# A change to a kernel

A Trainium2 kernel in raw Bass. Each change is traced through the code before it is run; then its result is given, and at the end why.

## The inputs

From the reference program:

~~~python
D_MODEL = 1024
BATCH = 1
SEQ = 1024
DEPTH = 1
HEAD_DIM = 64
N_DIFF_HEADS = 4
DIFF_V_DIM = 2 * HEAD_DIM
N_FOX_HEADS = 8
DIFF_WIDTH = N_DIFF_HEADS * DIFF_V_DIM
FOX_WIDTH = N_FOX_HEADS * HEAD_DIM
MIX_WIDTH = DIFF_WIDTH + FOX_WIDTH
ROT_DIM = HEAD_DIM // 4
ROPE_THETA = 500000.0
Q_BLOCK = 128
DQ_W = N_DIFF_HEADS * 2 * HEAD_DIM
DK_W = N_DIFF_HEADS * 2 * HEAD_DIM
DV_W = DIFF_WIDTH
FQ_W = FOX_WIDTH
FK_W = FOX_WIDTH
FV_W = FOX_WIDTH
FF_W = N_FOX_HEADS
IN_WIDTH = DQ_W + DK_W + DV_W + FQ_W + FK_W + FV_W + FF_W
IN_SPLITS = [DQ_W, DQ_W + DK_W, DQ_W + DK_W + DV_W, DQ_W + DK_W + DV_W + FQ_W,
             DQ_W + DK_W + DV_W + FQ_W + FK_W, DQ_W + DK_W + DV_W + FQ_W + FK_W + FV_W]
N_EXPERTS = 32
TOP_K = 4
D_EXPERT = D_MODEL
SWIGLU_ALPHA = 1.702
SWIGLU_LIMIT = 7.0
MOE_BLOCK = 128
PLE_DIM = 256
NORM_EPS = 1e-5
kernel_name = "hymba_style_diff_fox_moe_block"
_drawn_inputs = setup_inputs
def setup_inputs(seed: int = 0) -> dict:
    key = jax.random.key(seed)
    ks = jax.random.split(key, 24)
    nrm = jax.random.normal
    L, D, E, I = DEPTH, D_MODEL, N_EXPERTS, D_EXPERT
    return {
        "x": nrm(ks[0], (BATCH, SEQ, D), jnp.float32),
        "p": nrm(ks[1], (L, BATCH, SEQ, PLE_DIM), jnp.float32),
        "positions": (jnp.arange(SEQ, dtype=jnp.int32)[None, :]
                      + jax.random.randint(ks[2], (BATCH, 1), 0, 4096, dtype=jnp.int32)),
        "g_attn": 1.0 + 0.02 * nrm(ks[3], (L, D), jnp.float32),
        "w_in": nrm(ks[4], (L, D, IN_WIDTH), jnp.float32) * D ** -0.5,
        "lambda_q1": 0.1 * nrm(ks[5], (L, HEAD_DIM), jnp.float32),
        "lambda_k1": 0.1 * nrm(ks[6], (L, HEAD_DIM), jnp.float32),
        "lambda_q2": 0.1 * nrm(ks[7], (L, HEAD_DIM), jnp.float32),
        "lambda_k2": 0.1 * nrm(ks[8], (L, HEAD_DIM), jnp.float32),
        "g_subln": 1.0 + 0.02 * nrm(ks[9], (L, DIFF_V_DIM), jnp.float32),
        "b_forget": 2.0 + 0.5 * nrm(ks[10], (L, N_FOX_HEADS), jnp.float32),
        "w_out": nrm(ks[11], (L, MIX_WIDTH, D), jnp.float32) * MIX_WIDTH ** -0.5,
        "g_moe": 1.0 + 0.02 * nrm(ks[12], (L, D), jnp.float32),
        "w_router": nrm(ks[13], (L, D, E), jnp.float32) * D ** -0.5,
        "b_router": 0.01 * nrm(ks[14], (L, E), jnp.float32),
        "w_e1": nrm(ks[15], (L, E, D, 2 * I), jnp.float32) * D ** -0.5,
        "b_e1": 0.01 * nrm(ks[16], (L, E, 2 * I), jnp.float32),
        "w_e2": nrm(ks[17], (L, E, I, D), jnp.float32) * I ** -0.5,
        "b_e2": 0.01 * nrm(ks[18], (L, E, D), jnp.float32),
        "g_ple": 1.0 + 0.02 * nrm(ks[19], (L, D), jnp.float32),
        "w_ple_gate": nrm(ks[20], (L, D, D), jnp.float32) * D ** -0.5,
        "w_ple_proj": nrm(ks[21], (L, PLE_DIM, D), jnp.float32) * PLE_DIM ** -0.5,
        "g_final": 1.0 + 0.02 * nrm(ks[22], (D,), jnp.float32),
    }
def setup_inputs(seed=0):
    import zlib
    import numpy as np
    out = dict(_drawn_inputs(seed))
    spreads = {}
    factors = {'lambda_q1': 32.06, 'b_e1': 8.0, 'b_e2': 8.0, 'g_ple': 45.312, 'g_final': 7.969}
    for name, (base, spread) in spreads.items():
        noise = np.random.default_rng([zlib.crc32(name.encode()), seed]).standard_normal(out[name].shape)
        drawn = base * np.exp(spread * noise) if base else spread * noise
        out[name] = __import__('jax').numpy.asarray(drawn.astype(out[name].dtype))
    for name, factor in factors.items():
        out[name] = (out[name] * factor).astype(out[name].dtype)
    return out
~~~

## The kernel

This version passes the check below. Parts that the changes do not touch are left out, as marked.

~~~python
from contextlib import ExitStack
import numpy as np
import concourse.bass as bass
from concourse import mybir
F32 = mybir.dt.float32
F32R = mybir.dt.float32r
I32 = mybir.dt.int32
U32 = mybir.dt.uint32
ALU = mybir.AluOpType
ACT = mybir.ActivationFunctionType
AX = mybir.AxisListType
ds = bass.ds
P = 128
D = 1024
T = 1024
KD = D // P
NT = T // P
# ... lines 18 to 25 left out
E_ = 32
TOPK = 4
# ... lines 28 to 32 left out
NPASS = (T * TOPK + E_ * (BR - 1)) // BR + 1
DQ0, DK0, DV0 = 0, 512, 1024
FQ0, FK0, FV0, FF0 = 1536, 2048, 2560, 3072
TWO_PI_1 = 6.28125
TWO_PI_2 = float(np.float32(2 * np.pi - 6.28125) // np.float32(2.0 ** -21) * 2.0 ** -21)
TWO_PI_3 = 2 * np.pi - 6.28125 - TWO_PI_2
PI_BELOW = 3.1415925
ROUND = 1.5 * 2.0 ** 23
class Steps:
    def __init__(self, eng, sem, start=0):
        self.eng, self.sem, self.start, self.n = eng, sem, start, 0
    def step(self, ins):
        self.n += 1
        ins.then_inc(self.sem, 1)
        self.eng.wait_ge(self.sem, self.start + self.n)
def settle(eng, sem):
    eng.sem_inc(sem("settled"), 1)
def phase_prepare(nc, dram, g, sem):
    with ExitStack() as ctx:
        def sb(name, shape, dt=F32):
            return ctx.enter_context(nc.sbuf_tensor(name, shape, dt))
        def ps(name, shape, dt=F32):
            return ctx.enter_context(nc.psum_tensor(name, shape, dt))
        x_in = [sb(f"x_in{j}", [P, D]) for j in range(2)]
        x_scaled = [sb(f"x_scaled{j}", [P, D]) for j in range(2)]
        squares = [sb(f"squares{j}", [P, D]) for j in range(2)]
        ssq = sb("ssq", [P, 2])
        rstd = sb("rstd", [P, 2])
# ... lines 61 to 69 stand in the diff
        lam_e = sb("lam_e", [P, 2])
        w_f = sb("w_f", [P, KD, N_FOX])
        b_f = sb("b_f", [N_FOX, 1])
        z = sb("z", [N_FOX, T])
        z_e = sb("z_e", [N_FOX, T])
        z_l = sb("z_l", [N_FOX, T])
        ones8 = sb("ones8", [N_FOX, T])
        turned = [ps(f"turned{j}", [P, KD, P]) for j in range(2)]
        z_ps = ps("z_ps", [N_FOX, T])
        xT, ident = g["xT"], g["ident"]
        block = ctx.enter_context(nc.Block())
        @block.sync
# ... lines 82 to 93 stand in the diff
                sp.dma_start(lam_in[:, n, :], dram[name][0].partition_broadcast(P)).then_inc(sem("a_lam"), 16)
            sp.dma_start(g["mask"][:, :], dram["c_mask"]).then_inc(sem("a_mask"), 16)
            sp.dma_start(g["rot"][:, :], dram["c_rot"]).then_inc(sem("a_rot"), 16)
            sp.dma_start(g["gain"][:, 0:1], dram["g_subln"]).then_inc(sem("a_gain"), 16)
            sp.wait_ge(sem("a_negc"), 1)
            sp.dma_start(dram["negc"], z_e[:, :]).then_inc(sem("a_out"), 16)
            sp.wait_ge(sem("a_out"), 16)
            sp.wait_ge(sem("a_mask"), 16)
            sp.wait_ge(sem("a_rot"), 16)
        @block.scalar
        def _(act):
            with act.Fori(0, NT // 2) as i:
                for j in range(2):
# ... lines 107 to 122 stand in the diff
            pool.wait_ge(sem("a_half"), 1)
            with pool.Fori(0, NT // 2) as i:
                for j in range(2):
                    pool.wait_ge(sem("a_mean"), 2 * i + j + 1)
                    nc.gpsimd.tensor_tensor(rstd[:, j:j + 1], rstd[:, j:j + 1], g["minus_half"][:, 0:1], ALU.pow).then_inc(sem("a_rstd"), 1)
        @block.tensor
        def _(pe):
            pe.wait_ge(sem("a_ident"), 16)
            with pe.Fori(0, NT // 2) as i:
                for j in range(2):
                    pe.wait_ge(sem("a_xs"), 2 * i + j + 1)
                    pe.wait_ge(sem("a_turned_free"), 2 * i + j + 1)
                    for k in range(KD):
                        ins = nc.tensor.transpose(turned[j][:, k, :], x_scaled[j][:, k * P:(k + 1) * P], ident[:, :])
                    ins.then_inc(sem("a_turned"), 1)
            pe.wait_ge(sem("a_turned_free"), NT + 2)
            pe.wait_ge(sem("a_wf"), 16)
            for h in range(2):
                for k in range(KD):
                    ins = nc.tensor.matmul(z_ps[:, h * 512:(h + 1) * 512], w_f[:, k, :],
                                           xT[:, k, h * 512:(h + 1) * 512], start=k == 0, stop=k == KD - 1)
            ins.then_inc(sem("a_zps"), 1)
        @block.vector
        def _(dve):
# ... lines 147 to 154 stand in the diff
                    dve.wait_ge(sem("a_rstd"), 2 * i + j + 1)
                    nc.vector.tensor_scalar(x_scaled[j][:, :], x_in[j][:, :], rstd[:, j:j + 1], None,
                                            ALU.mult).then_inc(sem("a_xs"), 1)
                    dve.wait_ge(sem("a_xs"), 2 * i + j + 1)
                    dve.sem_inc(sem("a_x_free"), 1)
                for j in range(2):
                    dve.wait_ge(sem("a_turned"), 2 * i + j + 1)
# ... lines 162 to 167 stand in the diff
            own.step(nc.vector.memset(ones8[:, :], 1.0))
            nc.vector.tensor_scalar(z[:, :], z_ps[:, :], b_f[:, 0:1], None, ALU.add).then_inc(sem("a_z"), 1)
            dve.wait_ge(sem("a_z"), 1)
            nc.vector.scalar_tensor_tensor(z_l[:, :], z[:, :], -1.0, z[:, :], ALU.mult, ALU.min).then_inc(sem("a_z"), 1)
            dve.wait_ge(sem("a_ze"), 1)
            nc.vector.tensor_scalar(z_e[:, :], z_e[:, :], 1.0, None, ALU.add).then_inc(sem("a_z"), 1)
            dve.wait_ge(sem("a_zl"), 1)
            own.step(nc.vector.tensor_scalar(z[:, :], z[:, :], 0.0, None, ALU.min))
            own.step(nc.vector.tensor_tensor(z_l[:, :], z_l[:, :], z[:, :], ALU.subtract))
            nc.vector.tensor_tensor_scan(z_e[:, :], ones8[:, :], z_l[:, :], 0.0, ALU.mult, ALU.add).then_inc(sem("a_negc"), 1)
            dve.wait_ge(sem("a_lam"), 64)
            for n in range(2):
                nc.vector.tensor_tensor_reduce(lam_junk[:, :], lam_in[:, 2 * n, :], lam_in[:, 2 * n + 1, :], 1.0, 0.0,
                                               ALU.mult, ALU.add, lam_s[:, n:n + 1]).then_inc(sem("a_lams"), 1)
                dve.wait_ge(sem("a_lams"), n + 1)
            dve.wait_ge(sem("a_lame"), 1)
            own.step(nc.vector.tensor_tensor(g["neg_lam"][:, :], lam_e[:, 1:2], lam_e[:, 0:1], ALU.subtract))
# ... lines 185 to 205 stand in the diff
    NH = 4
    with ExitStack() as ctx:
        def sb(name, shape, dt=F32):
            return ctx.enter_context(nc.sbuf_tensor(f"{tag}_{name}", shape, dt))
        def ps(name, shape, dt=F32):
            return ctx.enter_context(nc.psum_tensor(f"{tag}_{name}", shape, dt))
        def s(name):
            return sem(f"{tag}_{name}")
        w_qkv = [sb(f"w_qkv{j}", [P, 3, KD, P]) for j in range(2)]
        q_raw = sb("q_raw", [P, T])
        k_raw = sb("k_raw", [P, T])
        qT = sb("qT", [P, T]) if diff else q_raw
        kT = sb("kT", [P, T]) if diff else k_raw
        v = sb("v", [P, NT, P])
        prob = [[sb(f"prob{b}{m}", [P, T]) for m in range(2)] for b in range(2)]
# ... lines 221 to 227 left out
        if not diff:
            negc = [sb(f"negc{m}", [P, T]) for m in range(2)]
            negc_d = [sb(f"negc_d{m}", [P, NT, P]) for m in range(2)]
        score = [ps(f"score{m}", [P, T]) for m in range(2)]
# ... lines 232 to 237 left out
        wr = dram["w_in"][0].rearrange("(k p) n -> p k n", p=P)
        block = ctx.enter_context(nc.Block())
        @block.sync
        def _(sp):
            with sp.Fori(0, NH // 2) as i:
                for j in range(2):
                    sp.wait_ge(s("w_free"), 2 * i + j + 1)
                    for n, c0 in enumerate((q0, k0, v0)):
                        sp.dma_start(w_qkv[j][:, n, :, :], wr[:, :, ds((2 * i + j) * P + c0, P)]).then_inc(s(f"w{j}"), 16)
                    if diff:
                        share = NPASS * BR // NH
                        sp.wait_ge(s("zeros"), 1)
                        sp.dma_start(dram["y"][ds((2 * i + j) * share, share), :].rearrange("(n p) d -> p n d", p=P),
                                     zeros[:, :].unsqueeze(1).broadcast_to([P, share // P, D])).then_inc(s("cleared"), 16)
                    if not diff:
                        sp.wait_ge(s("negc_free"), 2 * i + j + 1)
                        for m in range(2):
                            sp.dma_start(negc[m][:, :], dram["negc"][ds((2 * i + j) * 2 + m, 1), :].broadcast_to([P, T])
# ... lines 256 to 259 left out
        def _(pe):
            pe.sem_inc(s("w_free"), 2)
            with pe.Fori(0, NH // 2) as i:
                for j in range(2):
# ... lines 264 to 272 left out
                    if diff:
                        for n, raw in enumerate((q_raw, k_raw)):
# ... lines 275 to 350 left out
        def _(act):
# ... lines 352 to 354 left out
            with act.Fori(0, NH // 2) as i:
                for j in range(2):
# ... lines 357 to 391 left out
                    out = mixT[:, ds(n_head + (0 if diff else N_DIFF), 1), :].rearrange("p a t -> p (a t)")
# ... lines 393 to 395 left out
        def _(pool):
            if diff:
                nc.gpsimd.memset(zeros[:, :], 0.0).then_inc(s("zeros"), 1)
                with pool.Fori(0, NH // 2) as i:
                    for j in range(2):
                        n_head = 2 * i + j
                        for n, (raw, to) in enumerate(((q_raw, qT), (k_raw, kT))):
                            pool.wait_ge(s("raw"), per_raw * n_head + n + 1)
                            nc.gpsimd.tensor_tensor(to[:, :], raw[:, :], g["cos"][:, :], ALU.mult).then_inc(s("cos"), 1)
                        pool.wait_ge(s("mean"), n_head + 1)
                        nc.gpsimd.tensor_tensor(o_ss[:, :], o_ss[:, :], g["minus_half"][:, :], ALU.pow).then_inc(s("rstd"), 1)
            else:
                pool.sem_inc(s("negc_free"), 1)
                with pool.Fori(0, NH // 2) as i:
                    for j in range(2):
                        n_head = 2 * i + j
                        for m in range(2):
                            pool.wait_ge(s("negc"), 32 * n_head + 32)
                            nc.gpsimd.tensor_tensor(negc_d[m][:, :, :], negc[m][:, :].rearrange("p (a t) -> p a t", t=P),
                                                    g["mask"][:, T - P:T].unsqueeze(1).broadcast_to([P, NT, P]),
                                                    ALU.add).then_inc(s("negc_d"), 1)
        @block.vector
        def _(dve):
# ... lines 419 to 421 left out
            with dve.Fori(0, NH // 2) as i:
                own = Steps(dve, s("dve"), i * per)
                for j in range(2):
                    n_head = 2 * i + j
                    if diff:
                        for n, to in enumerate((qT, kT)):
                            dve.wait_ge(s("rotated"), 2 * n_head + n + 1)
                            own.step(nc.vector.tensor_tensor(prob[0][n][:, :], score[n][:, :], g["sin"][:, :], ALU.mult))
                            dve.wait_ge(s("cos"), 2 * n_head + n + 1)
                            nc.vector.tensor_tensor(to[:, :], to[:, :], prob[0][n][:, :], ALU.add).then_inc(s("roped"), 1)
# ... lines 432 to 456 left out
                    for step in range(NT + 2):
                        if diff and 1 <= step <= NT:
                            normalise(step - 1)
                        if step < NT:
                            width = (step + 1) * P
                            for m in range(2):
# ... lines 463 to 468 left out
                                if diff:
                                    own.step(nc.vector.tensor_tensor_reduce(
                                        p[:, 0:width], score[m][:, 0:width], g["mask"][:, T - width:T], 1.0, 3 * NEG,
# ... lines 472 to 498 left out
                assert own.n == per, own.n
DVE_STEPS_DIFF = 2 * (2 + 3 * NT + 2 * NT + NT + 2)
DVE_STEPS_FOX = 2 * (2 * NT + 2 * (NT - 1) + 3 * NT)
def phase_route(nc, dram, g, sem):
    with ExitStack() as ctx:
        def sb(name, shape, dt=F32):
            return ctx.enter_context(nc.sbuf_tensor(f"c_{name}", shape, dt))
        def ps(name, shape, dt=F32):
            return ctx.enter_context(nc.psum_tensor(f"c_{name}", shape, dt))
        def s(name):
            return sem(f"c_{name}")
        w_out = sb("w_out", [P, KD, D])
        w_r = sb("w_r", [P, KD, E_])
        b_r = sb("b_r", [P, E_])
        g_moe = sb("g_moe", [P, D])
        before = sb("before", [P, P])
        ones = sb("ones", [P, P])
        tokens = sb("tokens", [P, NT], I32)
        zeros = sb("zeros", [P, E_ * T // P], I32)
# ... lines 518 to 526 left out
        squares = [sb(f"squares{j}", [P, D]) for j in range(2)]
        ssq = sb("ssq", [P, 2])
        rstd = sb("rstd", [P, 2])
        logits = sb("logits", [P, E_])
        top = sb("top", [P, 8])
        top_i = sb("top_i", [P, 8], U32)
        top_f = sb("top_f", [P, 8])
        neg_top = sb("neg_top", [P, 1])
        gsum = sb("gsum", [P, 1])
        onehot = sb("onehot", [P, NT, TOPK, E_])
        chosen = sb("chosen", [P, E_])
        chosen_sum = sb("chosen_sum", [P, E_])
        place = sb("place", [P, NT, TOPK])
        place_e = sb("place_e", [P, TOPK, E_])
# ... lines 541 to 547 stand in the diff
        pass_start = sb("pass_start", [P, E_])
        counts = sb("counts", [P, E_])
        ones32 = sb("ones32", [P, E_])
        big = sb("big", [P, NT * TOPK, E_])
        in_pass = sb("in_pass", [1, NPASS, E_])
        in_tmp = sb("in_tmp", [1, NPASS, E_])
        tab = sb("tab", [1, 3, NPASS])
        tab_t = sb("tab_t", [1, NPASS])
        acc = [ps(f"acc{j}", [P, D]) for j in range(2)]
        turned = ps("turned", [P, KD, P])
        rt_ps = ps("rt_ps", [P, E_])
# ... lines 559 to 570 stand in the diff
            sp.dma_start(before[:, :], dram["c_before"]).then_inc(s("w_r"), 16)
            sp.dma_start(tokens[:, :], dram["c_tokens"]).then_inc(s("tokens"), 16)
            sp.wait_ge(s("zeros"), 1)
            sp.dma_start(dram["lists"].rearrange("(p n) a -> p (n a)", p=P), zeros[:, :]).then_inc(s("cleared"), 16)
            with sp.Fori(0, NT // 2) as i:
                for j in range(2):
                    sp.wait_ge(s("x_free"), 2 * i + j + 1)
                    sp.dma_start(x_in[j][:, :], dram["x"][0, ds((2 * i + j) * P, P), :]).then_inc(s(f"x{j}"), 16)
            sp.wait_ge(s("cleared"), 16)
        def pipeline(eng, step):
            step(0, 0)
            with eng.Fori(0, NT // 2 - 1) as i:
                for c in (1, 2):
# ... lines 584 to 586 left out
        def _(pool):
# ... lines 588 to 590 left out
            nc.gpsimd.memset(ones[:, :], 1.0).then_inc(s("ones"), 1)
# ... lines 592 to 598 left out
            def scatter(t):
                pool.wait_ge(s("lists"), t + 1)
                for k in range(TOPK):
# ... lines 602 to 604 left out
            put_stage(0)
            put_stage(1)
            root(0)
            pool.wait_ge(s("cleared"), 16)
            pool.wait_ge(s("tokens"), 16)
            for t in range(NT):
                if t + 2 < NT:
                    put_stage(t + 2)
                if t + 1 < NT:
                    root(t + 1)
                if t:
                    scatter(t - 1)
            scatter(NT - 1)
            pool.wait_ge(s("scattered"), 16 * NT * TOPK)
# ... lines 619 to 633 stand in the diff
            def count(t):
                pe.wait_ge(s("chosen"), t + 1)
                nc.tensor.matmul(pl_ps[:, :], before[:, :], chosen[:, :], start=True, stop=False)
                nc.tensor.matmul(pl_ps[:, :], ones[:, :], chosen_sum[:, :], start=False, stop=True).then_inc(s("place"), 1)
            def step(i, c):
                t, j = 2 * i + c, c % 2
                if c < NT - 1:
                    project(i, c + 1)
                pe.wait_ge(s("hn"), t + 1)
                pe.wait_ge(s("hT"), t + 1)
                for k in range(KD):
                    ins = nc.tensor.transpose(turned[:, k, :], hn[j][:, k * P:(k + 1) * P], ident[:, :])
                ins.then_inc(s("turned"), 1)
                pe.wait_ge(s("turned"), t + 1)
                if c < NT - 1:
                    pe.sem_inc(s("stage_free"), 1)
                if c:
                    count(t - 1)
                pe.wait_ge(s("hT"), t + 2)
                for k in range(KD):
                    ins = nc.tensor.matmul(rt_ps[:, :], hT[j][:, k, :], w_r[:, k, :], start=k == 0, stop=k == KD - 1)
                ins.then_inc(s("logits"), 1)
# ... lines 656 to 661 stand in the diff
            nc.tensor.matmul(pl_ps[:, :], ones[:, :], chosen_sum[:, :], start=True, stop=True).then_inc(s("place"), 1)
        @block.scalar
        def _(act):
            for j in range(2):
                act.sem_inc(s(f"h1_out{j}"), 16)
                act.sem_inc(s(f"hn_out{j}"), 16)
            def squares_of(i, c):
                t, j = 2 * i + c, c % 2
                act.wait_ge(s("h1"), t + 1)
                nc.scalar.activation(squares[j][:, :], h1[j][:, :], ACT.Square, accum_out=ssq[:, j:j + 1]).then_inc(s("ssq"), 1)
                act.dma_start(dram["h1"][ds(t * P, P), :], h1[j][:, :]).then_inc(s(f"h1_out{j}"), 16)
            def store(i, c):
                t, j = 2 * i + c, c % 2
                act.wait_ge(s("hn"), t + 1)
                act.dma_start(dram["hn"][ds(t * P, P), :], hn[j][:, :]).then_inc(s(f"hn_out{j}"), 16)
            def step(i, c):
                t = 2 * i + c
                if c < NT - 1:
                    squares_of(i, c + 1)
                act.wait_ge(s("neg_top"), t + 1)
                nc.scalar.activation(gates[:, ds(t * TOPK, TOPK)], top[:, 0:TOPK], ACT.Exp, bias=neg_top[:, 0:1],
                                     accum_out=gsum[:, 0:1]).then_inc(s("gates"), 1)
                if c < NT - 1:
                    store(i, c + 1)
# ... lines 686 to 692 left out
        def _(dve):
# ... lines 694 to 700 left out
            dve.wait_ge(s("w_r"), 64)
# ... lines 702 to 717 left out
            def choose(i, c):
                t = 2 * i + c
                own = Steps(dve, s("choose"), t * (4 + TOPK + 4))
# ... lines 721 to 728 left out
                for k in range(TOPK):
                    own.step(nc.vector.tensor_scalar(onehot[:, ds(t, 1), k, :].rearrange("p a e -> p (a e)"), experts[:, :],
                                                     top_f[:, k:k + 1], None, ALU.is_equal))
                oh = onehot[:, ds(t, 1), :, :].rearrange("p a k e -> p (a k) e")
# ... lines 733 to 735 left out
                gt = gates[:, ds(t * TOPK, TOPK)]
                own.step(nc.vector.reciprocal(gsum[:, :], gsum[:, :]))
                own.step(nc.vector.tensor_scalar(gt, gt, gsum[:, 0:1], None, ALU.mult))
                own.step(nc.vector.tensor_tensor(place_e[:, :, :], oh, gt.unsqueeze(2).broadcast_to([P, TOPK, E_]), ALU.mult))
                settle(dve, s)
                own.step(nc.vector.tensor_reduce(dense[:, ds(t, 1), :].rearrange("p a e -> p (a e)"),
                                                 place_e[:, :, :].rearrange("p k e -> p e k"), AX.X, ALU.add))
                assert own.n == 4 + TOPK + 4, own.n
            def put(i, c):
                t = 2 * i + c
                own = Steps(dve, s("put"), t * 6)
                oh = onehot[:, ds(t, 1), :, :].rearrange("p a k e -> p (a k) e")
                place_t = place[:, ds(t, 1), :].rearrange("p a k -> p (a k)")
                dve.wait_ge(s("place"), t + 1)
                own.step(nc.vector.tensor_copy(n_tmp[:, :], pl_ps[:, :]))
                own.step(nc.vector.tensor_tensor(place_e[:, :, :], oh, n_tmp[:, :].unsqueeze(1).broadcast_to([P, TOPK, E_]), ALU.mult))
# ... lines 752 to 754 left out
                own.step(nc.vector.scalar_tensor_tensor(row[:, :], top_f[:, 0:TOPK], float(T), place_t, ALU.mult, ALU.add))
                own.step(nc.vector.tensor_copy(lists_i[:, ds(t, 1), :].rearrange("p a k -> p (a k)"), row[:, :]))
                dve.sem_inc(s("lists"), 1)
            def step(i, c):
                t, j = 2 * i + c, c % 2
                dve.wait_ge(s("turned"), t + 1)
                nc.vector.tensor_copy(hT[j][:, :, :], turned[:, :, :]).then_inc(s("hT"), 1)
                if c:
                    put(i, c - 1)
                if c < NT - 1:
                    add(i, c + 1)
                choose(i, c)
                if c < NT - 1:
                    norm(i, c + 1)
# ... lines 769 to 773 left out
            own = Steps(dve, s("dve"))
# ... lines 775 to 778 left out
            for b in range(1, T // BR):
                own.step(nc.vector.tensor_scalar(n_tmp[:, :], counts[:, :], float(b * BR), None, ALU.is_gt))
                own.step(nc.vector.tensor_tensor(n_pass[:, :], n_pass[:, :], n_tmp[:, :], ALU.add))
            own.step(nc.vector.tensor_tensor_scan(pass_end[:, :], ones32[:, :], n_pass[:, :], 0.0, ALU.mult, ALU.add))
            own.step(nc.vector.tensor_tensor(pass_start[:, :], pass_end[:, :], n_pass[:, :], ALU.subtract))
            own.step(nc.vector.tensor_tensor(big[:, :, :], onehot[:, :, :, :].rearrange("p t k e -> p (t k) e"),
                                             pass_start[:, :].unsqueeze(1).broadcast_to([P, NT * TOPK, E_]), ALU.mult))
            own.step(nc.vector.tensor_reduce(first[:, :, :].rearrange("p t k -> p (t k)"), big[:, :, :], AX.X, ALU.add))
            own.step(nc.vector.scalar_tensor_tensor(first[:, :, :], first[:, :, :], float(BR), place[:, :, :], ALU.mult, ALU.add))
# ... lines 788 to 793 left out
            own.step(nc.vector.tensor_tensor(in_pass[:, :, :], in_pass[:, :, :], in_tmp[:, :, :], ALU.subtract))
            for n, values in enumerate((experts, pass_start, counts)):
                own.step(nc.vector.tensor_tensor(in_tmp[:, :, :], in_pass[:, :, :], over(values), ALU.mult))
                own.step(nc.vector.tensor_reduce(tab[:, n, :], in_tmp[:, :, :], AX.X, ALU.add))
            own.step(nc.vector.tensor_tensor(tab_t[:, :], passes[0:1, :], tab[:, 1, :], ALU.subtract))
            own.step(nc.vector.tensor_scalar(tab_t[:, :], tab_t[:, :], float(BR), None, ALU.mult))
            own.step(nc.vector.tensor_tensor(tab[:, 2, :], tab[:, 2, :], tab_t[:, :], ALU.subtract))
            own.step(nc.vector.tensor_scalar(tab[:, 2, :], tab[:, 2, :], 0.0, None, ALU.max))
            own.step(nc.vector.scalar_tensor_tensor(tab[:, 1, :], tab[:, 0, :], float(T), tab_t[:, :], ALU.mult, ALU.add))
            own.step(nc.vector.tensor_scalar(tab[:, 1, :], tab[:, 1, :], float(E_ * T - BR), None, ALU.min))
            own.step(nc.vector.tensor_copy(g["table"][:, 0:3 * NPASS], tab[:, :, :].rearrange("p a n -> p (a n)")))
            own.step(nc.vector.tensor_copy(g["table"][:, 3 * NPASS:], pass_end[0:1, E_ - 1:E_]))
def phase_experts(nc, dram, g, sem):
    with ExitStack() as ctx:
        def sb(name, shape, dt=F32):
            return ctx.enter_context(nc.sbuf_tensor(f"e_{name}", shape, dt))
        def ps(name, shape, dt=F32):
            return ctx.enter_context(nc.psum_tensor(f"e_{name}", shape, dt))
        def s(name):
            return sem(f"e_{name}")
# ... lines 814 to 846 left out
        def expert(eng, p):
            return eng.value_load(table[0:1, ds(p, 1)], min_val=0, max_val=E_ - 1)
        def first_row(eng, p):
            return eng.value_load(table[0:1, ds(p + NPASS, 1)], min_val=0, max_val=E_ * T - BR)
        def rows_left(eng, p):
            return eng.value_load(table[0:1, ds(p + 2 * NPASS, 1)], min_val=0, max_val=T)
# ... lines 853 to 857 left out
        def low(eng, vec, who, p, c):
            eng.wait_ge(s("hi"), C * p + c + 1)
            slot, cols = c % (AHEAD + 1), share[who]
            vec.tensor_tensor(lo[slot][:, :, cols], raw[c % RAW][:, :, cols], hi[slot][:, :, cols].bitcast(F32),
                              ALU.subtract).then_inc(s(f"lo_{who}"), 1)
        @block.sync
        def _(sp):
# ... lines 865 to 868 left out
            with sp.Fori(0, NPASS - 1) as p:
                with sp.If(rows_left(sp, p) > 0):
                    e = expert(sp, p)
                    for c in range(C):
# ... lines 873 to 877 left out
                        sp.dma_start(raw[c % RAW][:, :, :],
                                     src[:, ds(e, 1), half * KH:(half + 1) * KH, n * W:(n + 1) * W].rearrange("p e k n -> p (e k) n")
                                     ).then_inc(s(f"w{c}"), 16)
        @block.gpsimd
        def _(pool):
            pool.sem_inc(s("lo_pool"), C)
            def fetch_numbers(start):
                for b in range(PB):
                    pool.dma_start(rows_i[b][:, :], dram["lists"][ds(start + b * P, P), :]).then_inc(s(f"rows{b}"), 16)
# ... lines 887 to 913 left out
        def _(pe):
# ... lines 915 to 930 left out
            def up(p, c, blocks):
# ... lines 932 to 940 left out
                for b in range(blocks):
                    if half == 0:
                        nc.tensor.matmul(prod[j % 2][:, b, :], sel[:, :], b1[:, j * W:(j + 1) * W], start=True, stop=False)
                    for k in range(KH):
                        for i, (x, w) in enumerate(((xT_hi, w_hi), (xT_hi, w_lo), (xT_lo, w_hi))):
# ... lines 946 to 948 left out
            def down(p, n, blocks):
# ... lines 950 to 957 left out
                for b in range(blocks):
                    for k in range(KH):
                        for i, (a, w) in enumerate(((act_hi, w_hi), (act_hi, w_lo), (act_lo, w_hi))):
# ... lines 961 to 990 left out
        def _(act):
# ... lines 992 to 1007 left out
            with act.Fori(0, NPASS - 1) as p:
                rows = rows_left(act, p)
                y_rows = dram["y"][ds(p * BR, BR), :].rearrange("(b q) d -> q b d", q=P)
# ... lines 1011 to 1061 left out
        def _(dve):
# ... lines 1063 to 1071 left out
            nc.vector.tensor_tensor(b1[E_:2 * E_, :], y[E_:2 * E_, :], b1[E_:2 * E_, :].bitcast(F32), ALU.subtract
                                    ).then_inc(s("b1_split"), 1)
            def select(p):
                e = expert(dve, p)
                for part in range(2):
                    nc.vector.tensor_copy(sel[part * E_:(part + 1) * E_, :],
                                          ident[part * E_:(part + 1) * E_, ds(e + part * E_, 1)].broadcast_to([E_, P])
                                          ).then_inc(s("sel"), 1)
            def low_x(n, b):
                cols = slice(b * P, (b + 1) * P)
                dve.wait_ge(s("xT_hi"), PB * n + b + 1)
                nc.vector.tensor_tensor(xT_lo[:, :, cols], turned[:, :, :], xT_hi[:, :, cols].bitcast(F32),
                                        ALU.subtract).then_inc(s("xT"), 1)
# ... lines 1085 to 1091 left out
            with dve.Fori(0, NPASS - 1) as p:
# ... lines 1093 to 1108 left out
                def low_act(blocks, j):
                    dve.wait_ge(s("act_hi"), G1 * p + j + 1)
                    tiles = slice(FT * j, FT * (j + 1))
                    nc.vector.tensor_tensor(act_lo[:, tiles, 0:blocks, :], act_ps[j % 2][:, :, 0:blocks, :],
                                            act_hi[:, tiles, 0:blocks, :].bitcast(F32), ALU.subtract).then_inc(s("act"), 1)
# ... lines 1114 to 1141 left out
def phase_finish(nc, dram, g, sem, out):
    with ExitStack() as ctx:
        def sb(name, shape, dt=F32):
            return ctx.enter_context(nc.sbuf_tensor(f"z_{name}", shape, dt))
        def ps(name, shape, dt=F32):
            return ctx.enter_context(nc.psum_tensor(f"z_{name}", shape, dt))
        def s(name):
            return sem(f"z_{name}")
        KP = PLE // P
        w_gate = sb("w_gate", [P, KD, D])
# ... lines 1152 to 1155 left out
        y_rows = [sb(f"y_rows{j}", [P, TOPK, D]) for j in range(2)]
# ... lines 1157 to 1181 left out
        def _(sp):
            sp.dma_start(b2[:, :], dram["b_e2"][0]).then_inc(s("b2"), 16)
            def load(i, c):
                t, n, j = 2 * i + c, i + c // 2, c % 2
                sp.wait_ge(s("h1_free"), t + 1)
                sp.dma_start(h1[j][:, :], dram["h1"][ds(t * P, P), :]).then_inc(s(f"h1{j}"), 16)
                sp.wait_ge(s("p_free"), t + 1)
                sp.dma_start(p_in[j][:, :], dram["p"][0, 0, ds(t * P, P), :]).then_inc(s(f"p{j}"), 16)
# ... lines 1190 to 1192 left out
            sp.dma_start(w_gate[:, :, :], dram["w_ple_gate"][0].rearrange("(k p) n -> p k n", p=P)).then_inc(s("w_gate"), 16)
            sp.dma_start(g_final[:, :], dram["g_final"].partition_broadcast(P)).then_inc(s("g_final"), 16)
# ... lines 1195 to 1199 left out
        def _(pool):
            def gather(t):
                if t >= 2:
                    pool.wait_ge(s("h2"), t - 1)
                for k in range(TOPK):
                    nc.gpsimd.indirect_dma_start(out=y_rows[t % 2][:, k, :], out_offset=None, in_=dram["y"],
                                                 in_offset=bass.IndirectOffsetOnAxis(
                                                     ap=g["y_row"][:, t * TOPK + k:t * TOPK + k + 1], axis=0)
# ... lines 1208 to 1231 left out
        def _(pe):
# ... lines 1233 to 1245 left out
            def step(i, c):
                t, n_j, j = 2 * i + c, i + c // 2, c % 2
                if c < NT - 1:
                    turn_dense(i, c + 1)
                pe.wait_ge(s("hn"), t + 1)
                pe.wait_ge(s("hT"), t + 1)
                for k in range(KD):
                    ins = nc.tensor.transpose(turned[:, k, :], hn[j][:, k * P:(k + 1) * P], ident[:, :])
                ins.then_inc(s("h_turned"), 1)
                if c < NT - 1:
                    biases(i, c + 1)
                pe.wait_ge(s(f"p{j}"), 16 * n_j + 16)
                pe.wait_ge(s("proj_free"), t + 1)
                for k in range(KP):
                    ins = nc.tensor.transpose(proj_ps[:, k * P:(k + 1) * P], p_in[j][:, k * P:(k + 1) * P], ident[:, :])
                ins.then_inc(s("p_free"), 1)
                pe.wait_ge(s("pT"), t + 1)
                for n in range(2):
# ... lines 1264 to 1269 stand in the diff
                    for k in range(KD):
                        ins = nc.tensor.matmul(gate_ps[:, n * 512:(n + 1) * 512], hT[j][:, k, :],
                                               w_gate[:, k, n * 512:(n + 1) * 512], start=k == 0, stop=k == KD - 1)
                ins.then_inc(s("gate"), 1)
            pe.wait_ge(s("b2"), 16)
# ... lines 1275 to 1281 stand in the diff
            act.sem_inc(s("sig"), 1)
            def turn_dense(i, c):
                t, j = 2 * i + c, c % 2
                act.wait_ge(s("dense_turned"), t + 1)
                nc.scalar.activation(denseT[j][:, :], bias_ps[0:E_, 0:P], ACT.Copy).then_inc(s("denseT"), 1)
            def turn_p(i, c):
                t, j = 2 * i + c, c % 2
                act.wait_ge(s("p_free"), t + 3)
                nc.scalar.activation(pT[j][:, :, :], proj_ps[:, 0:PLE].rearrange("p (k t) -> p k t", t=P), ACT.Copy
                                     ).then_inc(s("pT"), 1)
            def sum_squares(i, c, of, ready):
                t, j = 2 * i + c, c % 2
                act.wait_ge(s(ready), t + 1)
                nc.scalar.activation(squares[j][:, :], h[j][:, :], ACT.Square, accum_out=stat[j][:, of:of + 1]
# ... lines 1296 to 1300 left out
            def store(i, c):
                t, j = 2 * i + c, c % 2
                act.wait_ge(s("final"), t + 1)
                act.dma_start(out[0, ds(t * P, P), :], result[j][:, :]).then_inc(s(f"out{j}"), 16)
            def step(i, c):
                if c:
                    sigmoid(i, c - 1)
                if c < NT - 1:
                    turn_dense(i, c + 1)
                turn_p(i, c)
                if c:
                    sum_squares(i, c - 1, 1, "h3")
                    store(i, c - 1)
                if c < NT - 1:
                    sum_squares(i, c + 1, 0, "h2")
# ... lines 1316 to 1326 left out
        def _(dve):
# ... lines 1328 to 1331 left out
            def combine(i, c):
                t, n_j, j = 2 * i + c, i + c // 2, c % 2
                own = Steps(dve, s("h2_steps"), t * TOPK)
# ... lines 1335 to 1339 left out
                dve.wait_ge(s(f"y{j}"), 16 * TOPK * n_j + 16 * TOPK)
                for k in range(TOPK):
                    ins = nc.vector.scalar_tensor_tensor(h[j][:, :], y_rows[j][:, k, :], gates[:, ds(t * TOPK + k, 1)],
                                                         h[j][:, :], ALU.mult, ALU.add)
                    if k < TOPK - 1:
# ... lines 1345 to 1368 left out
            def step(i, c):
                turn(i, c)
                if c:
                    finish(i, c - 1)
                if c < NT - 1:
                    combine(i, c + 1)
# ... lines 1375 to 1379 left out
def constants():
    k = np.arange(P)
    ident = np.eye(P, dtype=np.float32)
    mask = np.zeros((P, T), np.float32)
    mask[:, T - P:][k[None, :] > k[:, None]] = NEG
    inv = np.zeros((P, 1), np.float32)
    rot = np.zeros((P, P), np.float32)
    half = ROT // 2
    for h in range(0, P, HD):
        for n in range(half):
            f = np.float32(500000.0) ** np.float32(-2.0 * n / ROT)
# ... lines 1391 to 1393 left out
    before = (k[:, None] < k[None, :]).astype(np.float32)
    tokens = (np.arange(NT)[None, :] * P + k[:, None]).astype(np.int32)
    return {"c_ident": ident, "c_mask": mask, "c_inv_freq": inv, "c_rot": rot, "c_before": before,
            "c_tokens": tokens}
def build(nc, dram, out):
    for name, shape, dt in (("negc", (N_FOX, T), F32), ("h1", (T, D), F32), ("hn", (T, D), F32),
                            ("lists", (E_ * T, 1), I32), ("y", (NPASS * BR, D), F32)):
        dram[name] = nc.dram_tensor(f"scratch_{name}", shape, dt, kind="Internal").ap()
    with ExitStack() as ctx:
        sems = {}
        def sem(name):
            if name not in sems:
                sems[name] = nc.alloc_semaphore(name=name)
            return sems[name]
# ... lines 1408 to 1411 left out
        def sb(name, shape, dt=F32):
            return ctx.enter_context(nc.sbuf_tensor(name, shape, dt))
        g = {"ident": sb("ident", [P, P]), "minus_half": sb("minus_half", [P, NT]), "gates": sb("gates", [P, NT * TOPK]),
             "dense": sb("dense", [P, NT, E_]), "y_row": sb("y_row", [P, NT * TOPK], I32),
             "table": sb("table", [1, 3 * NPASS + 1], I32)}
        with nc.sbuf_tensor("mixT", [P, KD, T], F32) as mixT:
            g["mixT"] = mixT
            with ExitStack() as inner:
                for name, shape in (("xT", [P, KD, T]), ("mask", [P, T]), ("rot", [P, P]), ("gain", [P, 1]),
                                    ("neg_lam", [P, 1]), ("sin", [P, T]), ("cos", [P, T])):
# ... lines 1422 to 1433 left out
_INS = ["x", "p", "positions", "g_attn", "w_in", "lambda_q1", "lambda_k1", "lambda_q2", "lambda_k2",
        "g_subln", "b_forget", "w_out", "g_moe", "w_router", "b_router", "w_e1", "b_e1", "w_e2", "b_e2",
        "g_ple", "w_ple_gate", "w_ple_proj", "g_final"]
def kernel(**inputs):
# ... lines 1438 to 1442 left out
    arrays, dram = {}, {}
    given = {name: _np.ascontiguousarray(inputs[name]) for name in _INS}
    for name in ("g_attn", "g_ple"):
        given[name] = _np.ascontiguousarray(given[name].reshape(KD, P).T)
    for name in ("b_forget", "g_subln"):
        given[name] = _np.ascontiguousarray(given[name].T)
    given.update(constants())
    for name, a in given.items():
        arrays[f"in_{name}_dram"] = a
        dram[name] = nc.dram_tensor(f"in_{name}_dram", a.shape, _mybir.dt.from_np(a.dtype), kind="ExternalInput").ap()
    out = nc.dram_tensor("out_0_dram", (1, T, D), _mybir.dt.float32, kind="ExternalOutput").ap()
# ... lines 1454 to 1456 left out
~~~

## The check

Each version is built for the chip and then run in the instruction-level simulator with its race detector on. The run must end, and the outputs must be finite and agree with the reference within bounds. A version can fail by a data race, a semaphore race, a deadlock, NaN or inf, wrong values, a read of memory that it has not written, or a refusal by the build. The simulator fills memory that was never written with NaN and refuses most reads of bytes that still belong to an earlier tile.

## Change 1, to the kernel above

~~~diff
--- before.py
+++ after.py
@@ -61,9 +61,9 @@
         g_attn = sb("g_attn", [P, KD])
         pos_i = sb("pos_i", [P, T], I32)
         inv_freq = sb("inv_freq", [P, 1])
-        ang = sb("ang", [P, T])
-        turns = sb("turns", [P, T])
-        reduced = sb("reduced", [P, T])
+        ang = sb("ang", [P, P])
+        turns = sb("turns", [P, P])
+        reduced = [sb(f"reduced{n}", [P, T]) for n in range(2)]
         lam_in = sb("lam_in", [P, 4, HD])
         lam_junk = sb("lam_junk", [P, HD])
         lam_s = sb("lam_s", [P, 2])
@@ -82,12 +82,12 @@
         def _(sp):
             sp.dma_start(ident[:, :], dram["c_ident"]).then_inc(sem("a_ident"), 16)
             sp.dma_start(g_attn[:, :], dram["g_attn"]).then_inc(sem("a_g"), 16)
+            sp.dma_start(pos_i[:, :], dram["positions"][0].partition_broadcast(P)).then_inc(sem("a_pos"), 16)
+            sp.dma_start(inv_freq[:, :], dram["c_inv_freq"]).then_inc(sem("a_inv"), 16)
             with sp.Fori(0, NT // 2) as i:
                 for j in range(2):
                     sp.wait_ge(sem("a_x_free"), 2 * i + j + 1)
                     sp.dma_start(x_in[j][:, :], dram["x"][0, ds((2 * i + j) * P, P), :]).then_inc(sem(f"a_x{j}"), 16)
-            sp.dma_start(pos_i[:, :], dram["positions"][0].partition_broadcast(P)).then_inc(sem("a_pos"), 16)
-            sp.dma_start(inv_freq[:, :], dram["c_inv_freq"]).then_inc(sem("a_inv"), 16)
             sp.dma_start(w_f[:, :, :], dram["w_in"][0].rearrange("(k p) n -> p k n", p=P)[:, :, FF0:FF0 + N_FOX]).then_inc(sem("a_wf"), 16)
             sp.dma_start(b_f[:, :], dram["b_forget"]).then_inc(sem("a_bf"), 16)
             for n, name in enumerate(("lambda_q1", "lambda_k1", "lambda_q2", "lambda_k2")):
@@ -107,16 +107,15 @@
                     act.wait_ge(sem(f"a_x{j}"), 16 * i + 16)
                     nc.scalar.activation(squares[j][:, :], x_in[j][:, :], ACT.Square,
                                          accum_out=ssq[:, j:j + 1]).then_inc(sem("a_ssq"), 1)
+            act.wait_ge(sem("a_red"), 1)
+            for to, red in zip((g["sin"], g["cos"]), reduced):
+                nc.scalar.activation(to[:, :], red[:, :], ACT.Sin).then_inc(sem("a_sin"), 1)
             act.wait_ge(sem("a_z"), 2)
             nc.scalar.activation(z_e[:, :], z_l[:, :], ACT.Exp).then_inc(sem("a_ze"), 1)
             act.wait_ge(sem("a_z"), 3)
             nc.scalar.activation(z_l[:, :], z_e[:, :], ACT.Ln).then_inc(sem("a_zl"), 1)
             act.wait_ge(sem("a_lams"), 2)
             nc.scalar.activation(lam_e[:, :], lam_s[:, :], ACT.Exp).then_inc(sem("a_lame"), 1)
-            act.wait_ge(sem("a_red"), 1)
-            nc.scalar.activation(g["sin"][:, :], reduced[:, :], ACT.Sin).then_inc(sem("a_sin"), 1)
-            act.wait_ge(sem("a_red"), 2)
-            nc.scalar.activation(g["cos"][:, :], reduced[:, :], ACT.Sin).then_inc(sem("a_sin"), 1)
         @block.gpsimd
         def _(pool):
             nc.gpsimd.memset(g["minus_half"][:, :], -0.5).then_inc(sem("a_half"), 1)
@@ -147,8 +146,27 @@
             dve.sem_inc(sem("a_x_free"), 2)
             dve.sem_inc(sem("a_turned_free"), 2)
             dve.wait_ge(sem("a_g"), 16)
+            dve.wait_ge(sem("a_pos"), 16)
+            dve.wait_ge(sem("a_inv"), 16)
+            def angles(t):
+                own = Steps(dve, sem("a_rope"), t * 18)
+                a, n_turns = ang[:, :], turns[:, :]
+                own.step(nc.vector.tensor_copy(a, pos_i[:, ds(t * P, P)]))
+                own.step(nc.vector.tensor_scalar(a, a, inv_freq[:, 0:1], None, ALU.mult))
+                for red, quarter in zip(reduced, (0.0, 0.25)):
+                    red = red[:, ds(t * P, P)]
+                    own.step(nc.vector.tensor_scalar(n_turns, a, float(1 / (2 * np.pi)), quarter, ALU.mult, ALU.add))
+                    own.step(nc.vector.tensor_scalar(n_turns, n_turns, ROUND, None, ALU.add))
+                    own.step(nc.vector.tensor_scalar(n_turns, n_turns, ROUND, None, ALU.subtract))
+                    own.step(nc.vector.scalar_tensor_tensor(red, n_turns, -TWO_PI_1, a, ALU.mult, ALU.add))
+                    own.step(nc.vector.scalar_tensor_tensor(red, n_turns, -TWO_PI_2, red, ALU.mult, ALU.add))
+                    own.step(nc.vector.scalar_tensor_tensor(red, n_turns, -TWO_PI_3, red, ALU.mult, ALU.add))
+                    own.step(nc.vector.tensor_scalar(red, red, quarter * 2 * np.pi, None, ALU.add))
+                    own.step(nc.vector.tensor_scalar(red, red, PI_BELOW, -PI_BELOW, ALU.min, ALU.max))
+                assert own.n == 18, own.n
             with dve.Fori(0, NT // 2) as i:
                 for j in range(2):
+                    angles(2 * i + j)
                     dve.wait_ge(sem("a_ssq"), 2 * i + j + 1)
                     nc.vector.tensor_scalar(rstd[:, j:j + 1], ssq[:, j:j + 1], 1.0 / D, EPS, ALU.mult, ALU.add).then_inc(sem("a_mean"), 1)
                 for j in range(2):
@@ -162,6 +180,7 @@
                     nc.vector.tensor_tensor(xT[:, :, ds((2 * i + j) * P, P)], turned[j][:, :, :],
                                             g_attn[:, :].unsqueeze(2).broadcast_to([P, KD, P]),
                                             ALU.mult).then_inc(sem("a_turned_free"), 1)
+            dve.sem_inc(sem("a_red"), 1)
             own = Steps(dve, sem("a_dve"))
             dve.wait_ge(sem("a_zps"), 1)
             dve.wait_ge(sem("a_bf"), 16)
@@ -185,21 +204,6 @@
             own.step(nc.vector.tensor_scalar(g["neg_lam"][:, :], g["neg_lam"][:, :], -LAMBDA_INIT, None, ALU.add))
             dve.wait_ge(sem("a_gain"), 16)
             own.step(nc.vector.tensor_scalar(g["gain"][:, :], g["gain"][:, :], 1.0 - LAMBDA_INIT, None, ALU.mult))
-            dve.wait_ge(sem("a_pos"), 16)
-            dve.wait_ge(sem("a_inv"), 16)
-            own.step(nc.vector.tensor_copy(ang[:, :], pos_i[:, :]))
-            own.step(nc.vector.tensor_scalar(ang[:, :], ang[:, :], inv_freq[:, 0:1], None, ALU.mult))
-            for n, quarter in enumerate((0.0, 0.25)):
-                own.step(nc.vector.tensor_scalar(turns[:, :], ang[:, :], float(1 / (2 * np.pi)), quarter, ALU.mult, ALU.add))
-                own.step(nc.vector.tensor_scalar(turns[:, :], turns[:, :], ROUND, None, ALU.add))
-                own.step(nc.vector.tensor_scalar(turns[:, :], turns[:, :], ROUND, None, ALU.subtract))
-                if n:
-                    dve.wait_ge(sem("a_sin"), 1)
-                own.step(nc.vector.scalar_tensor_tensor(reduced[:, :], turns[:, :], -TWO_PI_1, ang[:, :], ALU.mult, ALU.add))
-                own.step(nc.vector.scalar_tensor_tensor(reduced[:, :], turns[:, :], -TWO_PI_2, reduced[:, :], ALU.mult, ALU.add))
-                own.step(nc.vector.scalar_tensor_tensor(reduced[:, :], turns[:, :], -TWO_PI_3, reduced[:, :], ALU.mult, ALU.add))
-                own.step(nc.vector.tensor_scalar(reduced[:, :], reduced[:, :], quarter * 2 * np.pi, None, ALU.add))
-                nc.vector.tensor_scalar(reduced[:, :], reduced[:, :], PI_BELOW, -PI_BELOW, ALU.min, ALU.max).then_inc(sem("a_red"), 1)
 def phase_attention(nc, dram, g, sem, diff):
     tag = "d" if diff else "f"
     q0, k0, v0 = (DQ0, DK0, DV0) if diff else (FQ0, FK0, FV0)
@@ -541,7 +545,6 @@
         row = sb("row", [P, TOPK])
         lists_i = sb("lists_i", [P, NT, TOPK], I32)
         first = sb("first", [P, NT, TOPK])
-        tmp4 = sb("tmp4", [P, TOPK])
         n_pass = sb("n_pass", [P, E_])
         n_tmp = sb("n_tmp", [P, E_])
         pass_end = sb("pass_end", [P, E_])
@@ -559,12 +562,11 @@
         pl_ps = ps("pl_ps", [P, E_])
         ident, gates, dense = g["ident"], g["gates"], g["dense"]
         block = ctx.enter_context(nc.Block())
-        H = KD // 2
         @block.sync
         def _(sp):
             wr = dram["w_out"][0].rearrange("(k p) n -> p k n", p=P)
             for k in range(0, KD, 2):
-                sp.dma_start(w_out[:, k:k + 2, :], wr[:, k:k + 2, :]).then_inc(s("w_out"), 16)
+                sp.dma_start(w_out[:, k:k + 2, :], wr[:, k:k + 2, :]).then_inc(s(f"w_out{k}"), 16)
             sp.dma_start(w_r[:, :, :], dram["w_router"][0].rearrange("(k p) n -> p k n", p=P)).then_inc(s("w_r"), 16)
             sp.dma_start(b_r[:, :], dram["b_router"][0].partition_broadcast(P)).then_inc(s("w_r"), 16)
             sp.dma_start(g_moe[:, :], dram["g_moe"][0].partition_broadcast(P)).then_inc(s("w_r"), 16)
@@ -619,15 +621,14 @@
         @block.tensor
         def _(pe):
             pe.sem_inc(s("stage_free"), 2)
-            pe.wait_ge(s("w_out"), 64)
-            pe.wait_ge(s("w_r"), 64)
-            pe.wait_ge(s("ones"), 1)
             def project(i, c):
                 t, j = 2 * i + c, c % 2
                 pe.wait_ge(s("stage"), t + 1)
                 pe.wait_ge(s("x_free"), t + 1)
                 for n in range(2):
                     for k in range(KD):
+                        if c == 0 and n == 0 and k % 2 == 0:
+                            pe.wait_ge(s(f"w_out{k}"), 16)
                         ins = nc.tensor.matmul(acc[j][:, n * 512:(n + 1) * 512], stage[j][:, k, :],
                                                w_out[:, k, n * 512:(n + 1) * 512], start=k == 0, stop=k == KD - 1)
                 ins.then_inc(s("acc"), 1)
@@ -656,6 +657,8 @@
             project(0, 0)
             pe.wait_ge(s("acc"), 1)
             pe.sem_inc(s("stage_free"), 1)
+            pe.wait_ge(s("w_r"), 64)
+            pe.wait_ge(s("ones"), 1)
             pipeline(pe, step)
             count(NT - 1)
             pe.wait_ge(s("chosen"), NT + 1)
@@ -1264,6 +1267,8 @@
                     for k in range(KP):
                         nc.tensor.matmul(proj_ps[:, n * 512:(n + 1) * 512], pT[j][:, k, :],
                                          w_proj[:, k, n * 512:(n + 1) * 512], start=k == 0, stop=k == KP - 1)
+                if c == 0:
+                    pe.wait_ge(s("w_gate"), 16)
                 pe.wait_ge(s("hT"), t + 2)
                 pe.wait_ge(s("sig"), t + 1)
                 for n in range(2):
@@ -1275,7 +1280,6 @@
             turn_dense(0, 0)
             biases(0, 0)
             pe.wait_ge(s("w_proj"), 16)
-            pe.wait_ge(s("w_gate"), 16)
             pipeline(pe, step)
         @block.scalar
         def _(act):
~~~

### Trace

1. Hunks in order.
- Buffers: `ang` and `turns` shrink from `[P, T]` to `[P, P]`; `reduced` becomes two `[P, T]` tensors.
- SP in prepare: the `pos_i` and `inv_freq` loads move ahead of the x loop.
- ACT in prepare: both `Sin` activations move to directly after the squares loop, behind a single wait `a_red >= 1`.
- DVE in prepare: `angles(t)` runs per token tile inside the loop on a new semaphore `a_rope`; one `sem_inc(a_red)` follows the loop; the old angle block at the end goes, with its `a_sin` wait.
- Route: `tmp4` and `H` go; four semaphores `w_out0/2/4/6` replace `w_out`; PE's waits on `w_out`, `w_r` and `ones` move.
- Finish: PE's `w_gate` wait moves into `step` under `c == 0`.

2. Space. The prepare buffers were 3 × 4096 = 12288 bytes per partition. They are now 512 + 512 + 2 × 4096 = 9216. Route loses a small tile. No region grows.

3. Do the first angle reads find written bytes? SP issues ident, g_attn, `pos_i` and `inv_freq` before its loop, with 16 on `a_pos` and 16 on `a_inv`. DVE has `dve.wait_ge(sem("a_pos"), 16)` and the same for `a_inv` ahead of the loop. Each semaphore has one DMA, so 16 means that all its data has landed, which is the condition the Trainium skill's DMA page gives for a completion count. The two x credits come from `dve.sem_inc(sem("a_x_free"), 2)` before those waits, so SP also enters its loop freely. The reads are covered.

4. Does the step count hold? `angles` has a copy and a multiply, 2 steps, then for each of two quarters three rounding operations, three reductions, one add and one clamp, 8 steps. 2 + 16 = 18, as asserted. Trip i=0, j=0: start 0, waits 1 to 18. j=1: t=1, start 18, waits 19 to 36. i=2, j=0: t=4, start 72, waits 73 to 90. Last, i=3, j=1: t=7, start 126, waits 127 to 144. Only these DVE instructions increment `a_rope`, and each is waited for before the next is issued, so no wait can be met by another increment. A start computed from loop variables also occurs in `Steps(dve, s("choose"), t * (4 + TOPK + 4))`.

5. Could a DVE read-after-write be stale? The VectorE page warns that program order alone does not make it safe. Here every operation is wrapped in `own.step`, which waits for that very instruction. `ang`, `turns` and the `red` slice are each read only after their writer's completion. The next tile overwrites `ang` after wait 18 of the previous one, so the write-after-read is also ordered.

6. Slices and operands. For t=7, `ds(t * P, P)` covers columns 896 to 1023 of `pos_i` and of both `reduced` tensors; t=0 covers 0 to 127. Eight tiles fill all 1024 columns. `red = red[:, ds(t * P, P)]` rebinds a local per quarter, so the stored list is not altered. All operands are SBUF, start at partition 0 and have shape `[P, P]`; `inv_freq[:, 0:1]` is a per-partition fp32 scalar. The in-place `red` operations use an identical pattern for input and output, with no shifted overlap. The formulas match the deleted ones term by term, with quarters 0.0 and 0.25 in the order sin, cos.

7. Is `a_red` raised early? `dve.sem_inc(sem("a_red"), 1)` is a sequencer action, and the PSUM page warns that a trailing sequencer increment does not signal completion of earlier engine work. The last writer of `reduced` is the clamp of t=7, and `own.step` waited for `a_rope >= 144` before the sequencer moved on. All slices are therefore complete before the increment. Only `xT` writes can be in flight at that point, and those signal through `a_turned_free`.

8. ACT order and a possible cycle. ACT does its squares, waits for `a_red`, runs two Sins, then waits `a_z >= 2`. DVE reaches `a_red` after loop work that needs ACT's `a_ssq`, Pool's `a_rstd` and PE's `a_turned`; none of these needs a Sin. After `a_red`, DVE waits for `a_zps`, which PE gives from `xT` and `w_f`. SP's later DMAs wait only for `a_x_free`. Then `a_z` 1 and 2, ACT's Exp, `a_z` 3, Ln, `a_lams`, and `a_lame` follow as before. No circle forms.

9. The removed `dve.wait_ge(sem("a_sin"), 1)` protected the single `reduced` from being overwritten while the sin activation read it. Each quarter now has its own tensor and nothing writes either after `a_red`, so the hazard is gone with the wait. `g["sin"]` and `g["cos"]` have no explicit wait in this block. Both are issued before ACT's Ln and lambda Exp; ACT's queue is strict FIFO by the skill's PSUM page, and DVE waits for the later `a_lame`. The block's own end is the builder's matter, but the writes now come earlier than they did.

10. Route weights. SP loops k = 0, 2, 4, 6, and each slab `w_out[:, k:k + 2, :]` raises its own semaphore by 16. In `project(0, 0)`, n=0: k=0 waits `w_out0` and uses slabs 0 and 1; k=2 waits `w_out2`; k=4 and k=6 likewise. n=1 reads the same slabs after all four waits. Later calls are `project(i, c + 1)`, with c at least 1, and they follow on the same PE queue. Is `c == 0` emitted anywhere else? `step` passes c+1, so only the direct call has c=0. Waiting inside an open accumulation group changes neither its flags nor its bank.

11. PE's moved waits. `project` reads `stage` and `w_out`, not `w_r`, `before` or `ones`. The first `w_r` matmul is in `step`, and the first `before` and `ones` use is in `count`; both sit in `pipeline(pe, step)`, after `pe.wait_ge(s("w_r"), 64)` (four DMAs of 16) and `ones >= 1`. The `w_r` loads precede SP's wait for `zeros`, and Pool's `ones` memset precedes its stage work. There is no dependence on PE.

12. `H`, `tmp4` and the old `w_out` name: no printed line still uses them. Hidden route lines could, and that cannot be settled here; every printed `put` line uses other tiles. Semaphore use rises by four in all; the full total cannot be formed.

13. Finish. The only `w_gate` reader is the gate matmul. `step(0, 0)` runs `if c == 0: pe.wait_ge(s("w_gate"), 16)` above that loop, and later steps follow on PE. Could SP need a PE step before issuing `w_gate`? The old code waited for `w_gate` before any step and passed, so SP reaches that DMA on initial credits alone. `w_proj` keeps its earlier wait. This closes.

14. Weighing. No printed line yields a race, stall or wrong number. The riskiest new access is ACT's read of the two `reduced` tensors behind a bare `sem_inc`; the `own.step` wait on the final clamp closes it. What remains is a deleted name used in an unseen line or a semaphore shortage, either of which would be a build refusal. The forecast is that the version should pass.

Verdict before the run: it passes the check (chance of passing: 89 in 100).

### Result

The version passed the check.

## Why change 1 passed

A near version failed with a semaphore race:

~~~text
SemaphoreRace: PE (I-5067) waits for semaphore $100 c_w_out >= 16, which can be met by SP (I-4875) (incremented it to 16) and also by SP (I-4878) (incremented it to 64): on hardware the wait may pass after either.
~~~

From that version to this one:

~~~diff
--- before.py
+++ after.py
@@ -567,5 +567,5 @@
             wr = dram["w_out"][0].rearrange("(k p) n -> p k n", p=P)
             for k in range(0, KD, 2):
-                sp.dma_start(w_out[:, k:k + 2, :], wr[:, k:k + 2, :]).then_inc(s("w_out"), 16)
+                sp.dma_start(w_out[:, k:k + 2, :], wr[:, k:k + 2, :]).then_inc(s(f"w_out{k}"), 16)
             sp.dma_start(w_r[:, :, :], dram["w_router"][0].rearrange("(k p) n -> p k n", p=P)).then_inc(s("w_r"), 16)
             sp.dma_start(b_r[:, :], dram["b_router"][0].partition_broadcast(P)).then_inc(s("w_r"), 16)
@@ -629,5 +629,5 @@
                     for k in range(KD):
                         if c == 0 and n == 0 and k % 2 == 0:
-                            pe.wait_ge(s("w_out"), 16 * (k // 2) + 16)
+                            pe.wait_ge(s(f"w_out{k}"), 16)
                         ins = nc.tensor.matmul(acc[j][:, n * 512:(n + 1) * 512], stage[j][:, k, :],
                                                w_out[:, k, n * 512:(n + 1) * 512], start=k == 0, stop=k == KD - 1)
~~~

The place most easily broken is the weight load in route. SP issues four DMAs for `w_out` without waiting between them, and PE now starts on a slab before all four are in. The line that keeps it right is `.then_inc(s(f"w_out{k}"), 16)`, paired with `pe.wait_ge(s(f"w_out{k}"), 16)`: each semaphore has one DMA, so 16 can only mean that this slab has landed.

The near version kept one semaphore, `c_w_out`, and waited for `16 * (k // 2) + 16`. Its message names the wait `>= 16`, which SP (I-4875) can meet, and also SP (I-4878), which brought the count to 64. Those are likely the first and the last of the four loads.

The rule comes from the DMA page of the Trainium skill, and the message agrees: a DMA's 16 are single increments from engines that finish independently, so two DMAs in flight on one semaphore can make up 16 between them while the first is incomplete. PE could then multiply by weights that had not arrived; that outcome was not run on a chip. In the kernel before the change one semaphore was sound because `pe.wait_ge(s("w_out"), 64)` asked for the full sum of all four.

The trace in hindsight. The forecast was right. Step 10 decided it: it found one semaphore per slab, each wait of 16 ahead of the matmuls that read the slab, and `c == 0` only in the direct call. It did not say why a shared count would fail, though step 3 used the one-DMA rule for `a_pos`. Step 8 has one false sentence: SP's later DMAs do not wait only for `a_x_free`, since the store to `dram["negc"]` also stands behind `sp.wait_ge(sem("a_negc"), 1)`. That does not change its conclusion: every load that DVE needs is issued before that wait, and only SP waits for `a_out`. The counts stand on recount: 12288 and 9216 bytes, 18 steps, a last wait of 144, columns 896 to 1023. Step 12 left unseen uses of `H` and `tmp4` and the semaphore total open; the pass settles both for the build. Step 13 rested on the old order having passed, with part of SP's block left out; the run ended, so no stall arose there.

To carry over. When one wait for the full total of several DMAs is split into waits for each part, check that each part has its own semaphore, or that the increments a wait does not count are ordered after that wait or after the increments it counts, since partial counts on a shared one can otherwise come from any of the DMAs in flight.
